# A change to a kernel

A Trainium2 kernel in raw Bass. Each change is traced through the code before it is run; then its result is given, and at the end why.

## The inputs

From the reference program:

~~~python
D_MODEL = 1024
BATCH = 1
SEQ = 512
DEPTH = 1
EPS = 1e-6
HG_HEADS = 8
HG_DK = 128
HG_DV = D_MODEL // HG_HEADS
HG_KW = HG_HEADS * HG_DK
HG_VW = HG_HEADS * HG_DV
HG_CHUNK = 32
CONV_WIDTH = D_MODEL
CONV_K = 31
IN_SIZES = (HG_KW, HG_KW, HG_VW, HG_VW, CONV_WIDTH, CONV_WIDTH, D_MODEL, D_MODEL)
IN_SPLITS = tuple(int(s) for s in np.cumsum(IN_SIZES)[:-1])
N_IN = sum(IN_SIZES)
PEER_HEADS = 8
PEER_NKEYS = 128
PEER_EXPERTS = PEER_NKEYS * PEER_NKEYS
PEER_DQ = 256
PEER_TOPK = 16
PEER_BLOCK = 128
DEPTH_2 = 2
N_MIXERS = 3
HEAD_DIM = 64
BLOCK = 128
D_FF = 4 * D_MODEL
A_HEADS = D_MODEL // HEAD_DIM
A_GROUPS = ((128, 1, 6), (512, 4, 5), (2048, 16, 5))
B_HEADS = D_MODEL // (2 * HEAD_DIM)
C_HEADS = D_MODEL // HEAD_DIM
C_KV_HEADS = 4
C_GROUP = C_HEADS // C_KV_HEADS
GRID_W = 64
ROPE_THETA = 10000.0
AXIS_ROPE_DIM = HEAD_DIM // 2
NUM_BUCKETS = 32
REL_MAX_DISTANCE = 1024
REL_BIAS_HEADS = A_HEADS
_drawn_inputs = setup_inputs
def setup_inputs(seed=0):
    out = dict(first_inputs(seed))
    for name, value in second_inputs(seed + 1).items():
        if name != "x":
            out[name + "_2"] = value
    return out
def setup_inputs(seed=0):
    import zlib
    import numpy as np
    out = dict(_drawn_inputs(seed))
    spreads = {}
    factors = {'ada_b': 2.876,
     'norm1_g': 6.731,
     'hg_norm_g': 8.0,
     'conv_b': 7.927,
     'conv_ln_g': 8.0,
     'conv_ln_b': 8.0,
     'norm2_g': 6.133,
     'norm_mix_g_2': 4.848,
     'norm_final_g_2': 8.237,
     'b_lambda_2': 4.903,
     'b_subln_g_2': 46.441,
     'norm_mlp_g_2': 3.424}
    for name, (base, spread) in spreads.items():
        noise = np.random.default_rng([zlib.crc32(name.encode()), seed]).standard_normal(out[name].shape)
        drawn = base * np.exp(spread * noise) if base else spread * noise
        out[name] = jnp.asarray(drawn.astype(out[name].dtype))
    for name, factor in factors.items():
        out[name] = (out[name] * factor).astype(out[name].dtype)
    return out
~~~

## The kernel

This version passes the check below. Parts that the changes do not touch are left out, as marked.

~~~python
from contextlib import ExitStack, contextmanager
import numpy as np
import concourse.bass as bass
from concourse import mybir
from concourse.alu_op_type import AluOpType as ALU
P = 128
T = 512
D = 1024
KT = D // P
TT = T // P
EPS = 1e-6
HEADS = 8
CONV_K = 31
LEVELS = (64, 32, 16, 8, 4, 2, 1)
# ... lines 15 to 17 left out
A_GROUPS = ((128, 1, 6), (512, 4, 5), (2048, 16, 5))
# ... lines 19 to 23 left out
LOWEST = -3.0e38
STRIP = T + (TT - 1) * P
RING = 4
BANKS = 4
# ... lines 28 to 40 left out
RS_HEAD, RS_LN, RS_B = 1, 9, 15
# ... lines 42 to 44 left out
        self.eng, self.sem, self.count, self.regs = eng, sem, 0, []
    def value(self):
        v = self.count
        for reg, per in self.regs:
# ... lines 49 to 55 left out
    def done(self, ins):
        self.mark(ins)
        self.wait()
    def wait_but_last(self):
        v = self.count - 1
        for reg, per in self.regs:
# ... lines 62 to 72 left out
def build(nc, panels, xT, cols, consts, lmask, keysT, oh, rel, blam, ada_rest, outT, gdram, adram, btab, strips_dram):
# ... lines 74 to 77 left out
    v_, s_, g_, t_ = nc.vector, nc.scalar, nc.gpsimd, nc.tensor
    ctx = ExitStack()
    with ctx:
# ... lines 81 to 87 left out
        def sem(name):
            return ctx.enter_context(nc.semaphore(name))
        ps = ctx.enter_context(nc.psum_tensor("ps", [P, 8, 512], F32))
        hT = sb("hT", [P, KT, T])
        BF16 = mybir.dt.bfloat16
        uT, uT_r = both("uT", [P, KT, T])
        ring, ring_r = both("ring", [P, RING, KT, P])
        high_w = sb("high_w", [P, RING, KT, P], F32R)
        sq, sq_r = both("sq", [P, KT, T])
        st = sb("st", [P, 4, T])
        ms, sr, rt, rstd = (st[:, n, :] for n in range(4))
# ... lines 99 to 105 left out
        with nc.sbuf_tensor("arena", [P, 27520], F32) as arena:
# ... lines 107 to 111 left out
        ident, iota = cst[:, 0:P], cst[:, P:2 * P]
        def view(at, *shape):
            n = int(np.prod(shape))
            a = arena[:, at:at + n]
            if len(shape) == 1:
                return a
            names = "abcd"[:len(shape)]
            return a.rearrange("p (" + " ".join(names) + ") -> p " + " ".join(names),
                               **{names[k]: shape[k] for k in range(1, len(shape))})
# ... lines 121 to 176 left out
        qT, kT = (view(4096 * n, KT, T) for n in range(2))
        qT_r = parts[0]
        vtok = view(8192, TT, D)
        pb = view(12288, 2, 2, TT, T)
        strip = view(20480, 2, STRIP)
        pt = view(22272, 2, TT, T)
        qs = sq[:, 3:5, :]
        ks = sq[:, 5:7, :]
        vf = view(22272, 2, T)
        vs = view(26368, 2, TT, P)
        zs = slot[:, :, 0:A_HEADS * TT].rearrange("p a (b c) -> p a b c", c=TT)
        wg = sb("wg", [P, 3, TT])
        gm = sb("gm", [P, 4, TT])
        nm = sb("nm", [P, 2, TT])
        rz = sb("rz", [P, 2, TT])
        mx = sb("mx", [P, 2, TT])
        zt = sb("zt", [P, 2, TT])
# ... lines 194 to 200 stand in the diff
        bank_free = [sem(f"bank_free{i}") for i in range(BANKS)]
        x_in, c_in, in_ready = sem("x_in"), sem("c_in"), sem("in_ready")
        dve_step, ones_set = sem("dve_step"), sem("ones_set")
        sq_ready, u_ready = sem("sq_ready"), sem("u_ready")
        stat_done, rs_ms, rs_sqrt = sem("stat_done"), sem("rs_ms"), sem("rs_sqrt")
# ... lines 206 to 227 left out
        vt_done, vt_sb = sem("vt_done"), sem("vt_sb")
        g_in = [sem(f"g_in{i}") for i in range(2)]
        hid_ready = [sem(f"hid_ready{i}") for i in range(3)]
        strip_in = [[sem(f"strip_in{s}{i}") for i in range(2)] for s in range(2)]
        att = []
# ... lines 233 to 240 stand in the diff
        def col(name, k=0):
            return cc[:, COLS[name] + k:COLS[name] + k + 1]
        @block.sync
        def _(sp):
            for j in range(RING):
                sp.dma_start(ring[:, j], panels[j]).then_inc(w_slot[j], 16)
            with sp.Fori(0, 8 * Q_END // RING - 1) as i:
# ... lines 248 to 251 left out
            sp.dma_start(outT, sq[:]).then_inc(out_done, 16)
            sp.wait_ge(out_done, 16)
        @block.tensor
        def _(pe):
            not_split = [8 * Q_HEADS]
            def start_panel(q8, j, split, unit=8):
                if unit == 4:
# ... lines 259 to 267 left out
            def panel(q8, j, x, n=T, unit=8, ready=None):
                split = isinstance(x, tuple)
                start_panel(q8, j, split, unit)
                out = ps[:, j % BANKS, 0:n]
                for k in range(KT):
                    if ready:
                        pe.wait_ge(ready[0], ready[1] + k + 1)
                    if split:
                        wh, wl = (w[:, j % RING, k, :] for w in (high_w, ring_r))
                        xh, xl = (part[:, k, :] for part in x)
                        t_.matmul(out, wh, xh, start=(k == 0), stop=False)
                        t_.matmul(out, wh, xl, start=False, stop=False)
                        last = t_.matmul(out, wl, xh, start=False, stop=(k == KT - 1))
                    else:
                        last = t_.matmul(out, ring[:, j % RING, k, :], x[:, k, 0:n], start=(k == 0), stop=(k == KT - 1))
                last.then_inc(gemm_done, 1)
            def panel_tok(q8, j, x):
                start_panel(q8, j, True)
                for tt in range(TT):
                    out = ps[:, j % BANKS, tt * P:(tt + 1) * P]
                    for k in range(KT):
# ... lines 289 to 292 left out
                        last = t_.matmul(out, xh, wl, start=False, stop=(k == KT - 1))
                last.then_inc(gemm_done, 1)
            def stat(idx, tiles, ready, at):
                if idx:
                    pe.wait_ge(rs_ms, idx)
                for k, tile in enumerate(tiles):
                    pe.wait_ge(ready, at + k + 1)
                    last = t_.matmul(ps[:, 4, :], ones[:], tile, start=(k == 0), stop=(k == len(tiles) - 1))
                last.then_inc(stat_done, 1)
            def normed(r):
                return u_ready, KT * r
            def square_sum(r, k):
                if k == 0 and r:
                    pe.wait_ge(rs_ms, RS_NORM[r])
                pe.wait_ge(sq_ready, KT * r + k + 1)
                ins = t_.matmul(ps[:, 4, :], ones[:], sq[:, k, :], start=(k == 0), stop=(k == KT - 1))
                if k == KT - 1:
                    ins.then_inc(stat_done, 1)
# ... lines 311 to 317 left out
            for tab in range(2):
                for half in range(2):
                    last = t_.matmul(ps[0:16, 4 + 2 * tab + half, :], rbs[:], ohs[:, tab, half * 512:half * 512 + 512],
                                     start=True, stop=True)
            last.then_inc(tab_done, 1)
# ... lines 323 to 326 left out
            def ada_columns(bank, sums):
                for o in range(8):
                    last = t_.matmul(ps[:, bank, o:o + 1], sums(o), ones[:, 0:1], start=True, stop=True)
                last.then_inc(ada_done, 1)
# ... lines 331 to 428 left out
            for k in range(KT):
                pe.wait_ge(cv_ready, k + 1)
                last = t_.matmul(ps[:, 6, :], ones[:], cv[:, k, :], start=(k == 0), stop=(k == KT - 1))
            last.then_inc(mean_done, 1)
# ... lines 433 to 447 left out
            for hp in range(16):
                if hp >= 4:
                    pe.wait_ge(sc_sb, hp - 3)
                for tt in range(TT):
                    last = t_.matmul(ps[:, hp % 4, tt * P:(tt + 1) * P], qpeer[:, hp, tt * P:(tt + 1) * P], ky[:, hp, :],
                                     start=True, stop=True)
                last.then_inc(sc_done, 1)
            pe.wait_ge(sc_sb, 16)
            for tt in range(TT):
# ... lines 457 to 460 left out
                for n in range(3):
                    last = t_.transpose(ps[:, 4, n * P:(n + 1) * P], slot[:, n, :], ident)
                last.then_inc(slot_tr, 1)
                with pe.Fori(0, 4) as c:
                    for j in range(4):
                        for par in range(2):
# ... lines 467 to 469 left out
                            for k in range(4):
                                last = t_.matmul(ps[:, 6 + par, k * P:(k + 1) * P], brng[:, 4 * par + k, :],
                                                 arng[:, 4 * par + k, :], start=True, stop=True)
                            last.then_inc(gmm_done, 1)
# ... lines 474 to 500 left out
            with pe.Fori(0, GROUPS // 2 - 1) as i:
# ... lines 502 to 505 left out
            def attention(s, r, q_qkv, q_wo):
                a = att[s]
                norm(r)
                for j in range(16):
                    panel(q_qkv + j // 8, j % 8, (uT_r, sq_r), ready=None if j else normed(r))
                def token_major(j):
# ... lines 512 to 514 left out
                    for tt in range(TT):
                        last = t_.transpose(ps[:, 4 + j % 2, tt * P:(tt + 1) * P], vf[:, j % 2, tt * P:(tt + 1) * P], ident)
                    last.then_inc(vt_done, 1)
                for j in range(8):
                    panel(q_qkv + 2, j, (uT_r, sq_r))
                    if j:
                        token_major(j - 1)
                token_major(7)
# ... lines 523 to 576 stand in the diff
                    logits(0, 0, 0)
                    logits(0, 0, 1)
# ... lines 579 to 599 stand in the diff
            hidden(1, Q_MLP_A, 4)
            attention(1, 5, Q_QKV_B, Q_WO_B)
            norm(6)
            hidden(2, Q_MLP_B, 4)
            norm(7)
        LAST = {1: Q_WOUT, 2: Q_PEER + 31, 4: Q_WO_A, 5: Q_MLP_A + 7, 6: Q_WO_B, 7: Q_MLP_B + 7}
        @block.scalar
        def _(act):
            for dst, src in ((cc[:], cols), (cst[:], consts), (ohs, oh), (rbs[:], rel), (lm, lmask),
                             (lam, blam)):
                act.dma_start(dst, src).then_inc(c_in, 16)
# ... lines 611 to 613 left out
            def high(q8, j):
                if isinstance(q8, int) and 8 * q8 + j >= 8 * Q_END:
                    return
                act.wait_ge(w_slot[j % RING], q8 * 32 + 16 * (j // RING + 1))
                s_.activation(high_w[:, j % RING], ring[:, j % RING], ACT.Copy).then_inc(hi_ready, 1)
            def root(idx, n):
                s_.activation(small[:, 94:95], ones[:, 0:1], ACT.Abs_reciprocal_sqrt).then_inc(warm, 1)
                act.wait_ge(warm, n + 1)
                act.wait_ge(rs_ms, idx + 1)
                s_.activation(rt[:], ms[:], ACT.Abs_reciprocal_sqrt).then_inc(rs_sqrt, 1)
            def square(r, k):
                if k == 0:
                    if r:
                        act.wait_ge(stat_done, RS_NORM[r])
# ... lines 628 to 633 left out
                s_.activation(sq[:, k, :], hT[:, k, :], ACT.Square).then_inc(sq_ready, 1)
# ... lines 635 to 646 left out
            def high_x(r):
                n = KT * SPLIT_NORM[r]
                if r < 2:
                    for k in range(KT):
                        act.wait_ge(upre, n + k + 1)
                        s_.activation(sq[:, k, :], sq[:, k, :], ACT.Identity,
                                      bias=ada[:, 24 * r + k:24 * r + k + 1]).then_inc(shifted, 1)
                for k in range(KT):
# ... lines 655 to 658 left out
                    s_.activation(uT_r[:, k, :], sq[:, k, :], ACT.Copy).then_inc(x_high, 1)
# ... lines 660 to 663 left out
            for n in range(4):
                s_.activation(gtab[:, n // 2, (n % 2) * 512:(n % 2) * 512 + 512], ps[0:16, 4 + n, :], ACT.Copy).then_inc(tab_sb, 1)
# ... lines 666 to 668 left out
            s_.activation(lbt[:, 0:16], lbt[:, 0:16], ACT.Exp).then_inc(lb_sem, 1)
# ... lines 670 to 677 left out
            def head_out(t):
                act.wait_ge(v_free, t * 1 + 3)
                act.wait_ge(og_ready, t * 1 + 2)
                s_.activation(ob[:], ps[:, 6, :], ACT.Copy).then_inc(o_copied, 1)
                act.wait_ge(o_copied, t * 1 + 2)
                s_.activation(osq[:], ob[:], ACT.Square).then_inc(osq_ready, 1)
            def head_root(t):
                act.wait_ge(rs_ms, t * 1 + (RS_HEAD + 1))
                s_.activation(rt[:], ms[:], ACT.Abs_reciprocal_sqrt).then_inc(rs_sqrt, 1)
# ... lines 687 to 835 left out
            def gates(g, par):
                for k in range(8):
                    act.dma_start(gi[:, par, k, :].rearrange("p (a t) -> p a t", a=TT),
                                  gdram[:, bass.ds(g * 8 + k, 1)].rearrange("a i j t -> j (i a) t")).then_inc(g_in[par], 16)
# ... lines 840 to 897 left out
            def attention(s, r, q_qkv):
                a = att[s]
                norm(r)
                def token_major(j):
                    act.wait_ge(vt_done, 8 * s + j + 1)
                    s_.activation(vtok[:, :, j * P:(j + 1) * P], ps[:, 4 + j % 2, :].rearrange("p (a b) -> p a b", a=TT),
                                  ACT.Copy).then_inc(vt_sb, 1)
                for j in range(24):
                    taken(q_qkv, j)
                    if j < 8:
                        ins = s_.activation(qT[:, j, :], ps[:, j % BANKS, :], ACT.Copy, scale=0.125)
                    elif j < 16:
                        ins = s_.activation(kT[:, j - 8, :], ps[:, j % BANKS, :], ACT.Copy)
                    else:
                        if j >= 18:
                            act.wait_ge(vt_done, 8 * s + j - 17)
                        ins = s_.activation(vf[:, j % 2, :], ps[:, j % BANKS, :], ACT.Copy)
                    ins.then_inc(bank_free[j % BANKS], 1)
                    high(q_qkv, j + 3)
                    if j > 16:
                        token_major(j - 17)
                token_major(7)
                if s == 0:
                    act.wait_ge(strips_out, 64)
# ... lines 922 to 957 stand in the diff
                    act.wait_ge(bank_free[b], 2 * (q_qkv + 3))
                act.wait_ge(vt_sb, 8 * s + 8)
                stage(0, 0)
# ... lines 961 to 1007 stand in the diff
            hidden(1, Q_MLP_A, 4)
            act.wait_ge(lb_sem, 3)
            s_.activation(lamc[:, 0:2], lamc[:, 0:2], ACT.Exp).then_inc(lb_sem, 1)
            attention(1, 5, Q_QKV_B)
# ... lines 1012 to 1016 left out
        def _(ve):
# ... lines 1018 to 1022 left out
            def carry_waits():
                ve.sem_inc(carried, 1)
            def newton(idx):
                ve.wait_ge(rs_sqrt, idx * 1 + 1)
                S.done(v_.scalar_tensor_tensor(out=rstd[:], in0=rt[:], scalar=-0.5, in1=rt[:], op0=ALU.mult, op1=ALU.mult))
                S.done(v_.tensor_tensor(rstd[:], rstd[:], ms[:], ALU.mult))
                S.done(v_.scalar_tensor_tensor(out=rstd[:], in0=rstd[:], scalar=1.5, in1=rt[:], op0=ALU.add, op1=ALU.mult))
            def rsqrt(idx, width, bank=4):
                ve.wait_ge(stat_done, idx * 1 + 1)
                v_.tensor_scalar(ms[:], ps[:, bank, :], 1.0 / width, EPS, ALU.mult, ALU.add).then_inc(rs_ms, 1)
                newton(idx)
            def split_to(high, low, src):
                S.done(v_.tensor_scalar(high, src, 1.0, None, ALU.mult))
                return v_.tensor_tensor(low, src, high, ALU.subtract)
            def norm(r, gain):
# ... lines 1038 to 1042 left out
                if r in SPLIT_NORM:
                    for k in range(KT):
                        ve.wait_ge(x_high, KT * SPLIT_NORM[r] + k + 1)
                        v_.tensor_tensor((sq_r if r else ulo)[:, k, :], sq[:, k, :], uT_r[:, k, :], ALU.subtract).then_inc(u_ready, 1)
# ... lines 1047 to 1054 left out
            v_.tensor_tensor(lbt[:, 8:16], l1, lbt[:, 16:24], ALU.subtract).then_inc(lb_sem, 1)
# ... lines 1056 to 1071 left out
            def ada_out(nth, bank):
                ve.wait_ge(ada_done, nth * 1 + 1)
                to = ada[:, 8 * nth:8 * nth + 8] if isinstance(nth, int) else ada[:, bass.ds(nth * 8, 8)]
                v_.tensor_tensor(to, ps[:, bank, 0:8], ada_bias(nth * 8), ALU.add).then_inc(ada_evac, 1)
            ve.wait_ge(silu_c, 1)
            for n in range(16):
                s, k = n // 8, n % 8
                ve.wait_ge(w_slot[n % RING], 16 * (n // RING + 1))
                rows = ring[:, n % RING].rearrange("p a b -> p (a b)")
                if k == 0:
                    ins = v_.tensor_scalar(ada_front[:, s, :], rows, small[:, 0:1], None, ALU.mult)
                else:
                    ve.wait_ge(gemm_done, n)
                    ins = v_.scalar_tensor_tensor(out=ada_front[:, s, :], in0=rows, scalar=small[:, k:k + 1], in1=ada_front[:, s, :],
                                                  op0=ALU.mult, op1=ALU.add)
                ins.then_inc(gemm_done, 1)
# ... lines 1088 to 1248 left out
            def residual(q8, j, gain=None):
# ... lines 1250 to 1253 left out
                else:
                    ins = v_.tensor_tensor(hT[:, j, :], ps[:, j % BANKS, :], hT[:, j, :], ALU.add)
# ... lines 1256 to 1266 left out
            for tt in range(TT):
                for hp in range(16):
                    if tt == 0:
                        ve.wait_ge(sc_sb, hp + 1)
                    ins = best(qpeer[:, hp, tt * P:(tt + 1) * P], srep[:], sc16[:, hp, :], ix16u[:, hp, :])
# ... lines 1272 to 1286 left out
                for s in range(2):
# ... lines 1288 to 1292 left out
                    v_.tensor_reduce(slot[:, s, :], o3, AX.X, ALU.add).then_inc(slot_ready, 1)
                    ve.wait_ge(slot_ready, tt * 3 + (s + 1))
                g3 = slot[:, 2, :].rearrange("p (h k) -> p h k", k=TOPK)
                v_.tensor_tensor(g3, tops[:], tops[:, :, 0:1].broadcast_to([P, PEER_HEADS, TOPK]), ALU.subtract).then_inc(gate_in, 1)
# ... lines 1297 to 1303 left out
                with ve.Fori(0, 16) as i:
                    for par in range(2):
                        ve.wait_ge(gmm_done, i * 2 + (tt * 32 + par + 1))
                        for k in range(4):
                            t = i * 8 + (4 * par + k)
                            ins = v_.tensor_scalar(arng[:, 4 * par + k, :], iota[:], slotT[:, 0, bass.ds(t, 1)],
                                                   slotT[:, 2, bass.ds(t, 1)], ALU.is_equal, ALU.mult)
                            ins = v_.tensor_scalar(brng[:, 4 * par + k, :], iota[:], slotT[:, 1, bass.ds(t, 1)], None, ALU.is_equal)
                        ins.then_inc(hot_ready, 1)
            def tile(s, g, j, par, stored=False):
# ... lines 1314 to 1322 left out
                split_to(hid[par][0][:, j, :], hid[par][1][:, j, :], gel[:, j % 4, :]).then_inc(hid_ready[s], 1)
# ... lines 1324 to 1349 left out
            with S.loop(GROUPS // 2 - 1, 32) as i:
                stored_down(i * 2 + (q + 1), i * 2 + 1, 1)
                stored_down(i * 2 + (q + 2), i * 2 + 2, 0)
            down(0, q + GROUPS - 1)
            norm(2, lambda k: col("final", k))
# ... lines 1355 to 1378 stand in the diff
                    S.mark(v_.tensor_copy(zs[:, 1, sl, :], zt[:, hh, :].unsqueeze(1)))
                def combine_b(n, par):
                    for qt in range(TT):
                        ve.wait_ge(a["p_ready"], n * 8 + (4 + qt + 1))
                        S.mark(v_.reciprocal(rz[:, 0, qt:qt + 1], zt[:, 0, qt:qt + 1]))
                        S.done(v_.reciprocal(rz[:, 1, qt:qt + 1], zt[:, 1, qt:qt + 1]))
                        S.mark(v_.tensor_scalar(pb[:, par, 0, qt, :], pb[:, par, 0, qt, :], rz[:, 0, qt:qt + 1], None, ALU.mult))
                        S.done(v_.tensor_scalar(rz[:, 1, qt:qt + 1], rz[:, 1, qt:qt + 1], lamc[:, 3:4], None, ALU.mult))
                        v_.scalar_tensor_tensor(out=pb[:, par, 0, qt, :], in0=pb[:, par, 1, qt, :], scalar=rz[:, 1, qt:qt + 1],
                                                in1=pb[:, par, 0, qt, :], op0=ALU.mult, op1=ALU.add).then_inc(a["pn_ready"], 1)
                def out_b(u, par):
                    rsqrt(u + RS_B, P, 7)
                    S.done(v_.scalar_tensor_tensor(out=rt[:], in0=sq[:, 1 + par, :], scalar=subc[:, 0:1], in1=rstd[:],
                                                   op0=ALU.mult, op1=ALU.mult))
                    sl = slice(u, u + 1) if isinstance(u, int) else bass.ds(u, 1)
                    split_to(uT_r[:, sl, :], qT_r[:, sl, :], rt.unsqueeze(1)).then_inc(a["oT_ready"], 1)
                if s == 0:
# ... lines 1396 to 1403 stand in the diff
                    S.done(v_.tensor_tensor(zs[:, 0], zs[:, 0], zs[:, 2], ALU.add))
                    S.done(v_.tensor_reduce(gm[:, 0, :], zs[:, 0].rearrange("p h q -> p q h"), AX.X, ALU.max))
                    v_.tensor_tensor(zs[:, 0], zs[:, 0], gm[:, 0, :].unsqueeze(1).broadcast_to([P, A_HEADS, TT]), ALU.subtract).then_inc(a["lse"], 1)
                    ve.wait_ge(a["lse"], 4)
                    h0 = 0
                    for g, (_, _, nh) in enumerate(A_GROUPS):
                        S.done(v_.tensor_reduce(wg[:, g, :], zs[:, 1, h0:h0 + nh, :].rearrange("p h q -> p q h"), AX.X, ALU.add))
                        S.done(v_.tensor_scalar(wg[:, g, :], wg[:, g, :], 1.0 / nh, None, ALU.mult))
                        h0 += nh
                    S.done(v_.tensor_tensor(gm[:, 1, :], wg[:, 0, :], wg[:, 1, :], ALU.add))
                    S.done(v_.tensor_tensor(gm[:, 1, :], gm[:, 1, :], wg[:, 2, :], ALU.add))
# ... lines 1415 to 1430 stand in the diff
                    combine_b(0, 0)
                    with S.loop(3, 58) as i:
                        units(i * 2 + 1, 1, 0)
                        units(i * 2 + 1, 1, 1)
                        combine_b(i * 2 + 1, 1)
                        out_b(i * 2, 0)
                        units(i * 2 + 2, 0, 0)
                        units(i * 2 + 2, 0, 1)
                        combine_b(i * 2 + 2, 0)
                        out_b(i * 2 + 1, 1)
                    units(7, 1, 0)
                    units(7, 1, 1)
# ... lines 1443 to 1451 left out
            S.done(v_.tensor_tensor(lamc[:, 2:3], lamc[:, 1:2], lamc[:, 0:1], ALU.subtract))
            S.done(v_.tensor_scalar(lamc[:, 3:4], lamc[:, 2:3], -LAMBDA_INIT, None, ALU.add))
# ... lines 1454 to 1460 left out
        def _(po):
# ... lines 1462 to 1469 left out
            with po.Fori(0, N_SPLIT // RING) as i:
                for j in range(RING):
                    po.wait_ge(hi_ready, i * RING + (j + 1))
                    g_.tensor_tensor(ring_r[:, j], ring[:, j], high_w[:, j], ALU.subtract).then_inc(lo_ready, 1)
def lay_out(inputs):
# ... lines 1475 to 1479 left out
        up = up.reshape(groups, 8, P, KT, P)
# ... lines 1481 to 1493 left out
    up = f["peer_u"][0].reshape(NKEYS, P, KT, P).transpose(0, 3, 2, 1)
    up, down = (w.reshape(16, 8, P, KT, P) for w in (up, pan(f["peer_v"][0])))
# ... lines 1496 to 1510 left out
    s_, t_ = np.arange(P)[:, None], np.arange(P)[None, :]
# ... lines 1512 to 1523 left out
    for g, (win, dil, nh) in enumerate(A_GROUPS):
# ... lines 1525 to 1552 left out
~~~

## The check

Each version is built for the chip and then run in the instruction-level simulator with its race detector on. The run must end, and the outputs must be finite and agree with the reference within bounds. A version can fail by a data race, a semaphore race, a deadlock, NaN or inf, wrong values, a read of memory that it has not written, or a refusal by the build. The simulator fills memory that was never written with NaN and refuses most reads of bytes that still belong to an earlier tile.

## Change 1, to the kernel above

~~~diff
--- before.py
+++ after.py
@@ -194,7 +194,6 @@
         lbt = sb("lbt", [P, 24])
         lamc = sb("lamc", [P, 4])
         subc = sb("subc", [P, 1])
-        alb = view(12288, 3, T)
         w_slot = [sem(f"w_slot{i}") for i in range(RING)]
         hi_ready, lo_ready = sem("hi_ready"), sem("lo_ready")
         gemm_done = sem("gemm_done")
@@ -233,8 +232,9 @@
         for s in range(2):
             att.append({n: sem(f"{n}_{s}") for n in (
                 "staged", "lg_done", "nm_ready", "p_ready", "pn_ready", "tr_done", "pt_ready", "av_done",
-                "o_ready", "oT_ready", "lse")})
-        al_ready, alb_done, alb_sb = sem("al_ready"), sem("alb_done"), sem("alb_sb")
+                "o_ready", "oT_ready", "lse", "v_staged")})
+        al_ready, alb_done, weighed = sem("al_ready"), sem("alb_done"), sem("weighed")
+        o_high = sem("o_high")
         bsq_ready = sem("bsq_ready")
         out_done, carried = sem("out_done"), sem("carried")
         block = ctx.enter_context(nc.Block())
@@ -523,54 +523,64 @@
                 pe.wait_ge(vt_sb, 8 * s + 8)
                 for b in range(BANKS):
                     pe.wait_ge(bank_free[b], 2 * (q_qkv + 3))
+                def logit(n, par, hh, qt):
+                    if qt == 0:
+                        pe.wait_ge(a["staged"], n * 2 + 2)
+                    if not (isinstance(n, int) and n * 8 + 4 * hh + qt < 4):
+                        pe.wait_ge(a["nm_ready"], n * 8 + (4 * hh + qt - 3))
+                    t_.matmul(ps[:, qt, :], qs[64 * hh:64 * hh + 64, par, qt * P:(qt + 1) * P],
+                              ks[64 * hh:64 * hh + 64, par, :], start=True, stop=True).then_inc(a["lg_done"], 1)
+                def turn(par, src, u, qt):
+                    pe.wait_ge(a["pn_ready"], u * 4 + (qt + 1))
+                    pe.wait_ge(a["pt_ready"], u * 4 + (qt + 1))
+                    for kt in range(TT):
+                        last = t_.transpose(ps[:, 4 + qt % 2, kt * P:(kt + 1) * P],
+                                            pb[:, par, src, qt, kt * P:(kt + 1) * P], ident)
+                    last.then_inc(a["tr_done"], 1)
+                def weighted(n, par, hh, u, kt):
+                    if kt == 0:
+                        pe.wait_ge(a["pt_ready"], u * 4 + 6)
+                        pe.wait_ge(a["o_ready"], u * 1 + 1)
+                        pe.wait_ge(a["v_staged"], n * 1 + 1)
+                    ins = t_.matmul(ps[:, 6 + (hh if s == 0 else 0), :], vs[:, par, kt, :], pt[:, hh if s == 0 else par, kt, :],
+                                    start=(kt == 0), stop=(kt == TT - 1))
+                    if kt == TT - 1:
+                        ins.then_inc(a["av_done"], 1)
                 def logits(n, par, hh):
-                    pe.wait_ge(a["staged"], n * 3 + 3)
                     for qt in range(TT):
-                        if not (isinstance(n, int) and n * 8 + 4 * hh + qt < 4):
-                            pe.wait_ge(a["nm_ready"], n * 8 + (4 * hh + qt - 3))
-                        t_.matmul(ps[:, qt, :], qs[64 * hh:64 * hh + 64, par, qt * P:(qt + 1) * P],
-                                  ks[64 * hh:64 * hh + 64, par, :], start=True, stop=True).then_inc(a["lg_done"], 1)
+                        logit(n, par, hh, qt)
                 def values(n, par, hh, u, src):
                     for qt in range(TT):
-                        pe.wait_ge(a["pn_ready"], u * 4 + (qt + 1))
-                        pe.wait_ge(a["pt_ready"], u * 4 + (qt + 1))
-                        for kt in range(TT):
-                            last = t_.transpose(ps[:, 4 + qt % 2, kt * P:(kt + 1) * P],
-                                                pb[:, par, src, qt, kt * P:(kt + 1) * P], ident)
-                        last.then_inc(a["tr_done"], 1)
-                    pe.wait_ge(a["pt_ready"], u * 4 + 6)
-                    pe.wait_ge(a["o_ready"], u * 1 + 1)
-                    bank = 6 + (hh if s == 0 else 0)
+                        turn(par, src, u, qt)
                     for kt in range(TT):
-                        last = t_.matmul(ps[:, bank, :], vs[:, par, kt, :], pt[:, hh if s == 0 else par, kt, :],
-                                         start=(kt == 0), stop=(kt == TT - 1))
-                    last.then_inc(a["av_done"], 1)
+                        weighted(n, par, hh, u, kt)
+                def quarters(i, c, more=True, before=True):
+                    for qt in range(TT):
+                        if more:
+                            logit(i * 2 + (c + 1) // 2, (c + 1) // 2 % 2, (c + 1) % 2, qt)
+                        if before:
+                            weighted(i * 2 + (c - 1) // 2, (c - 1) // 2 % 2, (c - 1) % 2, i * 4 + (c - 1), qt)
+                        turn(c // 2 % 2, c % 2, i * 4 + c, qt)
                 def bstat(u):
                     pe.wait_ge(rs_ms, u * 1 + RS_B)
                     pe.wait_ge(bsq_ready, u * 1 + 1)
                     t_.matmul(ps[:, 7, :], ones[:], sq[:, 0, :], start=True, stop=True).then_inc(stat_done, 1)
                 if s == 0:
                     logits(0, 0, 0)
+                    quarters(0, 0, before=False)
                     with pe.Fori(0, 3) as i:
-                        logits(i * 2, 0, 1)
-                        values(i * 2, 0, 0, i * 4, 0)
-                        logits(i * 2 + 1, 1, 0)
-                        values(i * 2, 0, 1, i * 4 + 1, 1)
-                        logits(i * 2 + 1, 1, 1)
-                        values(i * 2 + 1, 1, 0, i * 4 + 2, 0)
-                        logits(i * 2 + 2, 0, 0)
-                        values(i * 2 + 1, 1, 1, i * 4 + 3, 1)
-                    logits(6, 0, 1)
-                    values(6, 0, 0, 12, 0)
-                    logits(7, 1, 0)
-                    values(6, 0, 1, 13, 1)
-                    logits(7, 1, 1)
-                    values(7, 1, 0, 14, 0)
-                    values(7, 1, 1, 15, 1)
+                        for c in range(1, 5):
+                            quarters(i, c)
+                    quarters(3, 1)
+                    quarters(3, 2)
+                    quarters(3, 3, more=False)
+                    for kt in range(TT):
+                        weighted(7, 1, 1, 15, kt)
                     pe.wait_ge(al_ready, 1)
+                    pe.wait_ge(a["o_ready"], 18)
                     for g in range(3):
                         for qt in range(TT):
-                            last = t_.matmul(ps[:, g, qt * P:(qt + 1) * P], wg[:, g, qt:qt + 1].to_broadcast([P, P]), ident,
+                            last = t_.matmul(ps[:, 5 + g, qt * P:(qt + 1) * P], wg[:, g, qt:qt + 1].to_broadcast([P, P]), ident,
                                              start=True, stop=True)
                     last.then_inc(alb_done, 1)
                 else:
@@ -579,21 +589,20 @@
                     with pe.Fori(0, 3) as i:
                         logits(i * 2 + 1, 1, 0)
                         logits(i * 2 + 1, 1, 1)
-                        values(None, 0, 0, i * 2, 0)
+                        values(i * 2, 0, 0, i * 2, 0)
                         bstat(i * 2)
                         logits(i * 2 + 2, 0, 0)
                         logits(i * 2 + 2, 0, 1)
-                        values(None, 1, 0, i * 2 + 1, 0)
+                        values(i * 2 + 1, 1, 0, i * 2 + 1, 0)
                         bstat(i * 2 + 1)
                     logits(7, 1, 0)
                     logits(7, 1, 1)
-                    values(None, 0, 0, 6, 0)
+                    values(6, 0, 0, 6, 0)
                     bstat(6)
-                    values(None, 1, 0, 7, 0)
+                    values(7, 1, 0, 7, 0)
                     bstat(7)
-                pe.wait_ge(a["oT_ready"], 8)
                 for j in range(8):
-                    panel(q_wo, j, (uT_r, qT_r))
+                    panel(q_wo, j, (uT_r, qT_r), ready=None if j else (a["oT_ready"], 0))
                     behind(4 if s == 0 else 6, j)
             attention(0, 3, Q_QKV_A, Q_WO_A)
             norm(4)
@@ -922,36 +931,59 @@
                 def strips(u, hh):
                     act.dma_start(strip[:, hh:hh + 1, :], strips_dram[bass.ds(u + s * A_HEADS, 1)].rearrange("u p y -> p u y"))\
                        .then_inc(strip_in[s][hh], 16)
+                def exp(n, par, hh, qt):
+                    act.wait_ge(a["nm_ready"], n * 8 + (4 * hh + qt + 1))
+                    s_.activation(pb[:, par, hh, qt, :], pb[:, par, hh, qt, :], ACT.Exp, bias=nm[:, hh, qt:qt + 1],
+                                  accum_out=zt[:, hh, qt:qt + 1]).then_inc(a["p_ready"], 1)
+                def turned(to, u, qt):
+                    act.wait_ge(a["tr_done"], u * 4 + (qt + 1))
+                    s_.activation(pt[:, to, :, qt * P:(qt + 1) * P],
+                                  ps[:, 4 + qt % 2, :].rearrange("p (a b) -> p a b", a=TT), ACT.Copy).then_inc(a["pt_ready"], 1)
                 def exps(n, par, hh, more=True):
                     for qt in range(TT):
-                        act.wait_ge(a["nm_ready"], n * 8 + (4 * hh + qt + 1))
-                        s_.activation(pb[:, par, hh, qt, :], pb[:, par, hh, qt, :], ACT.Exp, bias=nm[:, hh, qt:qt + 1],
-                                      accum_out=zt[:, hh, qt:qt + 1]).then_inc(a["p_ready"], 1)
+                        exp(n, par, hh, qt)
                     if more:
                         strips(n * 2 + (hh + 2), hh)
-                def values(n, par, hh, u):
+                def out_a(n, hh, u):
+                    act.wait_ge(a["av_done"], u * 1 + 1)
+                    rows = slice(64 * hh, 64 * hh + 64)
+                    s_.activation(qT[rows, bass.ds(n, 1), :] if not isinstance(n, int) else qT[rows, n:n + 1, :],
+                                  ps[rows, 6 + hh, :], ACT.Copy).then_inc(a["o_ready"], 1)
+                def values_b(par, u):
                     for qt in range(TT):
-                        act.wait_ge(a["tr_done"], u * 4 + (qt + 1))
-                        s_.activation(pt[:, hh if s == 0 else par, :, qt * P:(qt + 1) * P],
-                                      ps[:, 4 + qt % 2, :].rearrange("p (a b) -> p a b", a=TT), ACT.Copy).then_inc(a["pt_ready"], 1)
+                        turned(par, u, qt)
                     act.wait_ge(a["av_done"], u * 1 + 1)
-                    if s == 0:
-                        rows = slice(64 * hh, 64 * hh + 64)
-                        s_.activation(qT[rows, bass.ds(n, 1), :] if not isinstance(n, int) else qT[rows, n:n + 1, :],
-                                      ps[rows, 6 + hh, :], ACT.Copy).then_inc(a["o_ready"], 1)
-                    else:
-                        s_.activation(sq[:, 1 + par, :], ps[:, 6, :], ACT.Copy).then_inc(a["o_ready"], 1)
-                        act.wait_ge(a["o_ready"], u * 1 + 2)
-                        act.wait_ge(stat_done, u * 1 + RS_B)
-                        s_.activation(sq[:, 0, :], sq[:, 1 + par, :], ACT.Square).then_inc(bsq_ready, 1)
-                        act.wait_ge(rs_ms, u * 1 + (RS_B + 1))
-                        s_.activation(rt[:], ms[:], ACT.Abs_reciprocal_sqrt).then_inc(rs_sqrt, 1)
-                def stage(n, par):
+                    s_.activation(sq[:, 1 + par, :], ps[:, 6, :], ACT.Copy).then_inc(a["o_ready"], 1)
+                    act.wait_ge(a["o_ready"], u * 1 + 2)
+                    act.wait_ge(stat_done, u * 1 + RS_B)
+                    s_.activation(sq[:, 0, :], sq[:, 1 + par, :], ACT.Square).then_inc(bsq_ready, 1)
+                    act.wait_ge(rs_ms, u * 1 + (RS_B + 1))
+                    s_.activation(rt[:], ms[:], ACT.Abs_reciprocal_sqrt).then_inc(rs_sqrt, 1)
+                def stage_qk(n, par):
                     sl = slice(n, n + 1) if isinstance(n, int) else bass.ds(n, 1)
                     s_.activation(qs[:, par:par + 1, :], qT[:, sl, :], ACT.Copy).then_inc(a["staged"], 1)
                     s_.activation(ks[:, par:par + 1, :], kT[:, sl, :], ACT.Copy).then_inc(a["staged"], 1)
+                def stage_v(n, par):
                     vsl = slice(n * P, n * P + P) if isinstance(n, int) else bass.ds(n * P, P)
-                    s_.activation(vs[:, par], vtok[:, :, vsl], ACT.Copy).then_inc(a["staged"], 1)
+                    s_.activation(vs[:, par], vtok[:, :, vsl], ACT.Copy).then_inc(a["v_staged"], 1)
+                def stage(n, par):
+                    stage_qk(n, par)
+                    stage_v(n, par)
+                def quarters(i, c, more=True, fetch_more=True, old=True, staging=True):
+                    n, u = i * 2 + c // 2, i * 4 + c
+                    for qt in range(TT):
+                        if more:
+                            exp(i * 2 + (c + 1) // 2, (c + 1) // 2 % 2, (c + 1) % 2, qt)
+                        if qt == 0 and old:
+                            out_a(i * 2 + (c - 2) // 2, c % 2, i * 4 + (c - 2))
+                        turned(c % 2, u, qt)
+                        if qt == 1 and staging:
+                            if c % 2:
+                                stage_v(i * 2 + (c + 1) // 2, (c + 1) // 2 % 2)
+                            else:
+                                stage_qk(i * 2 + c // 2 + 1, (c // 2 + 1) % 2)
+                    if more and fetch_more:
+                        strips(i * 4 + (c + 3), (c + 1) % 2)
                 strips(0, 0)
                 strips(1, 1)
                 for b in range(BANKS):
@@ -961,47 +993,40 @@
                 stage(1, 1)
                 if s == 0:
                     exps(0, 0, 0)
-                    with act.Fori(0, 3) as i:
-                        exps(i * 2, 0, 1)
-                        values(i * 2, 0, 0, i * 4)
-                        exps(i * 2 + 1, 1, 0)
-                        values(i * 2, 0, 1, i * 4 + 1)
-                        stage(i * 2 + 2, 0)
-                        exps(i * 2 + 1, 1, 1)
-                        values(i * 2 + 1, 1, 0, i * 4 + 2)
-                        exps(i * 2 + 2, 0, 0)
-                        values(i * 2 + 1, 1, 1, i * 4 + 3)
-                        stage(i * 2 + 3, 1)
-                    exps(6, 0, 1)
-                    values(6, 0, 0, 12)
-                    exps(7, 1, 0, more=False)
-                    values(6, 0, 1, 13)
-                    exps(7, 1, 1, more=False)
-                    values(7, 1, 0, 14)
-                    values(7, 1, 1, 15)
+                    quarters(0, 0, old=False, staging=False)
+                    quarters(0, 1, old=False, staging=False)
+                    with act.Fori(0, 2) as i:
+                        for c in range(2, 6):
+                            quarters(i, c)
+                    for c in range(2, 6):
+                        quarters(2, c, fetch_more=c < 5)
+                    quarters(3, 2, fetch_more=False, staging=False)
+                    quarters(3, 3, more=False, staging=False)
                     act.wait_ge(a["lse"], 1)
                     s_.activation(zs[:, 2], zs[:, 1], ACT.Ln).then_inc(a["lse"], 1)
+                    out_a(7, 0, 14)
                     act.wait_ge(a["lse"], 3)
                     s_.activation(zs[:, 1], zs[:, 0], ACT.Exp).then_inc(a["lse"], 1)
-                    act.wait_ge(alb_done, 1)
-                    for g in range(3):
-                        s_.activation(alb[:, g, :], ps[:, g, :], ACT.Copy).then_inc(alb_sb, 1)
+                    out_a(7, 1, 15)
+                    for k in range(KT):
+                        act.wait_ge(weighed, k + 1)
+                        s_.activation(uT_r[:, k, :], qT[:, k, :], ACT.Copy).then_inc(o_high, 1)
                 else:
                     exps(0, 0, 0)
                     exps(0, 0, 1)
                     with act.Fori(0, 3) as i:
                         exps(i * 2 + 1, 1, 0)
                         exps(i * 2 + 1, 1, 1)
-                        values(None, 0, 0, i * 2)
+                        values_b(0, i * 2)
                         stage(i * 2 + 2, 0)
                         exps(i * 2 + 2, 0, 0)
                         exps(i * 2 + 2, 0, 1)
-                        values(None, 1, 0, i * 2 + 1)
+                        values_b(1, i * 2 + 1)
                         stage(i * 2 + 3, 1)
                     exps(7, 1, 0, more=False)
                     exps(7, 1, 1, more=False)
-                    values(None, 0, 0, 6)
-                    values(None, 1, 0, 7)
+                    values_b(0, 6)
+                    values_b(1, 7)
             attention(0, 3, Q_QKV_A)
             last_before(4, Q_WO_A)
             norm(4)
@@ -1355,24 +1380,34 @@
             def attention(s, r):
                 a = att[s]
                 norm(r, lambda k: col("mix0" if s == 0 else "mix1", k))
-                def units(n, par, hh):
+                def strip_wait(n, hh):
                     if isinstance(n, int):
                         ve.wait_ge(strip_in[s][hh], 16 * (n + 1))
                     else:
                         ve.wait_ge(strip_in[s][hh], n * 16 + 16)
+                def unit(n, par, hh, qt):
+                    ve.wait_ge(a["lg_done"], n * 8 + (4 * hh + qt + 1))
+                    carry_waits()
+                    S.done(v_.tensor_tensor_reduce(out=pb[:, par, hh, qt, :], in0=ps[:, qt, :],
+                                                   in1=strip[:, hh, P * (3 - qt):P * (3 - qt) + T], scale=1.0, scalar=LOWEST,
+                                                   op0=ALU.add, op1=ALU.max, accum_out=mx[:, hh, qt:qt + 1]))
+                    v_.tensor_scalar(nm[:, hh, qt:qt + 1], mx[:, hh, qt:qt + 1], -1.0, None, ALU.mult).then_inc(a["nm_ready"], 1)
+                def units(n, par, hh):
+                    strip_wait(n, hh)
                     for qt in range(TT):
-                        ve.wait_ge(a["lg_done"], n * 8 + (4 * hh + qt + 1))
-                        carry_waits()
-                        S.done(v_.tensor_tensor_reduce(out=pb[:, par, hh, qt, :], in0=ps[:, qt, :],
-                                                       in1=strip[:, hh, P * (3 - qt):P * (3 - qt) + T], scale=1.0, scalar=LOWEST,
-                                                       op0=ALU.add, op1=ALU.max, accum_out=mx[:, hh, qt:qt + 1]))
-                        v_.tensor_scalar(nm[:, hh, qt:qt + 1], mx[:, hh, qt:qt + 1], -1.0, None, ALU.mult).then_inc(a["nm_ready"], 1)
-                def scale_a(n, par, hh):
+                        unit(n, par, hh, qt)
+                def scale(n, par, hh, qt):
+                    ve.wait_ge(a["p_ready"], n * 8 + (4 * hh + qt + 1))
+                    S.done(v_.reciprocal(rz[:, hh, qt:qt + 1], zt[:, hh, qt:qt + 1]))
+                    v_.tensor_scalar(pb[:, par, hh, qt, :], pb[:, par, hh, qt, :], rz[:, hh, qt:qt + 1], None,
+                                     ALU.mult).then_inc(a["pn_ready"], 1)
+                def head_a(n, par, hh):
+                    strip_wait(n, hh)
                     for qt in range(TT):
-                        ve.wait_ge(a["p_ready"], n * 8 + (4 * hh + qt + 1))
-                        S.done(v_.reciprocal(rz[:, hh, qt:qt + 1], zt[:, hh, qt:qt + 1]))
-                        v_.tensor_scalar(pb[:, par, hh, qt, :], pb[:, par, hh, qt, :], rz[:, hh, qt:qt + 1], None,
-                                         ALU.mult).then_inc(a["pn_ready"], 1)
+                        unit(n, par, hh, qt)
+                        if qt:
+                            scale(n, par, hh, qt - 1)
+                    scale(n, par, hh, TT - 1)
                     h = n * 2 + hh
                     sl = slice(h, h + 1) if isinstance(h, int) else bass.ds(h, 1)
                     v_.tensor_copy(zs[:, 0, sl, :], mx[:, hh, :].unsqueeze(1))
@@ -1396,8 +1431,7 @@
                     with S.loop(4, 4 * 9) as i:
                         for par in range(2):
                             for hh in range(2):
-                                units(i * 2 + par, par, hh)
-                                scale_a(i * 2 + par, par, hh)
+                                head_a(i * 2 + par, par, hh)
                     S.wait()
                     ve.sem_inc(a["lse"], 1)
                     ve.wait_ge(a["lse"], 2)
@@ -1415,16 +1449,21 @@
                     S.done(v_.reciprocal(gm[:, 2, :], gm[:, 1, :]))
                     S.done(v_.tensor_scalar(gm[:, 2, :], gm[:, 2, :], float(len(A_GROUPS)), None, ALU.mult))
                     v_.tensor_tensor(wg[:], wg[:], gm[:, 2, :].unsqueeze(1).broadcast_to([P, 3, TT]), ALU.mult).then_inc(al_ready, 1)
-                    ve.wait_ge(alb_sb, 3)
+                    ve.wait_ge(alb_done, 1)
                     ve.wait_ge(a["o_ready"], 18)
-                    h = 0
-                    for g, (_, _, nh) in enumerate(A_GROUPS):
-                        for _ in range(nh):
-                            rows = slice(64 * (h % 2), 64 * (h % 2) + 64)
-                            S.done(v_.tensor_tensor(qT[rows, h // 2, :], qT[rows, h // 2, :], alb[rows, g, :], ALU.mult))
-                            if h % 2:
-                                split_to(uT_r[:, h // 2, :], qT_r[:, h // 2, :], qT[:, h // 2, :]).then_inc(a["oT_ready"], 1)
-                            h += 1
+                    group_of = [g for g, (_, _, nh) in enumerate(A_GROUPS) for _ in range(nh)]
+                    for k in range(KT):
+                        g0, g1 = group_of[2 * k], group_of[2 * k + 1]
+                        if g0 == g1:
+                            v_.tensor_tensor(qT[:, k, :], qT[:, k, :], ps[:, 5 + g0, :], ALU.mult).then_inc(weighed, 1)
+                        else:
+                            v_.tensor_tensor(qT[0:64, k, :], qT[0:64, k, :], ps[0:64, 5 + g0, :], ALU.mult)
+                            v_.tensor_tensor(qT[64:P, k, :], qT[64:P, k, :], ps[64:P, 5 + g1, :], ALU.mult).then_inc(weighed, 1)
+                        if k:
+                            ve.wait_ge(o_high, k)
+                            v_.tensor_tensor(qT_r[:, k - 1, :], qT[:, k - 1, :], uT_r[:, k - 1, :], ALU.subtract).then_inc(a["oT_ready"], 1)
+                    ve.wait_ge(o_high, KT)
+                    v_.tensor_tensor(qT_r[:, 7, :], qT[:, 7, :], uT_r[:, 7, :], ALU.subtract).then_inc(a["oT_ready"], 1)
                 else:
                     units(0, 0, 0)
                     units(0, 0, 1)
~~~

### Trace

1. Hunks in order.
- `alb` view removed. `v_staged`, `weighed` and `o_high` added, `alb_sb` removed.
- PE: `logit`, `turn`, `weighted` and `quarters` interleave three heads, using banks 0-3, 4/5 and 6/7. The alpha broadcast moves from banks 0-2 to 5-7. Panel 0 waits on `oT_ready` tile by tile.
- ACT: exp, evacuation, `out_a` and staging are re-sliced, and ACT writes `uT_r`.
- DVE: `head_a` runs `scale` one quarter behind `unit`. The weighing reads PSUM directly and writes `qT`, `qT_r`.

2. Unit coverage.
- PE runs c=0, then i=0..2 with c=1..4 (units 1..12), then 13, 14, 15, and a final `weighted(7, 1, 1, 15, kt)`.
- ACT runs 0, 1, then i=0,1 with c=2..5 (2..9), i=2 (10..13), then 14 and 15.
- At i=1, c=4, PE does logit unit 9 (n=4, par 0, hh 1), weighted unit 7 (n=3, par 1, hh 1) and turn unit 8 (par 0, src 0). The indices agree with unit = 2n+hh and par = n%2.

3. Staging counts.
- `staged` now rises by 2 per n, and the wait is `n * 2 + 2`. `v_staged` rises by 1, and the wait is `n * 1 + 1`.
- `stage_qk` runs at c=2 (n=2,4,6) and c=4 (n=3,5,7); `stage_v` at c=3 and c=5 for the same n.
- Logit unit 4 is in PE c=3, after ACT c=2 staged n=2. Weighted unit 4 is in PE i=1, c=1, after `stage_v(2)` at ACT c=3. No wait lacks its increment.

4. Can `stage_qk(2, 0)` overwrite `qs`/`ks` still being read by unit 0 or 1? At ACT c=2, qt=1, `exp` of unit 3 has waited `nm_ready` 13 and 14. DVE raised those after every logit of units 0..2, so the reads are over. For n=3 at c=4, exp of unit 5 covers units 2 and 3.

5. Can `stage_v(2, 0)` overwrite `vs[:, 0]` under weighted unit 1? At c=3, qt=0, `out_a` for unit 1 waits `av_done` 2, one quarter before the staging. At c=5 it waits for unit 3. Ordered.

6. `pt` has two slots. `turned(c % 2, u, 0)` overwrites the slot of unit c-2. `out_a(... i * 4 + (c - 2))` precedes it at qt=0 and waits `av_done` for that unit. Units 0 and 1 have no predecessor. Unit 14 follows `out_a` 12 and unit 15 follows `out_a` 13. This closes the largest reuse risk in the loop.

7. PSUM banks.
- Turn waits `pt_ready` u*4+qt+1. Weighted needs u*4+6 once four evacuations exist, so the start value is 2, and each turn waits for the evacuation two before it, which used the same bank.
- Weighted unit u waits `o_ready` u+1. The total of 18 after 16 outputs gives a start of 2, so output u-2, the same bank, is evacuated.
- Logit unit h, qt waits `nm_ready` 4h+qt-3, the DVE read of the prior unit in that bank.
- Accumulating groups in bank 6 or 7 are interrupted only by matmuls in other banks, so their bits survive `start`.

8. Deadlock trace for h=5, PE c=4.
- PE: logit(5,0), weighted(3,0), turn(4,0), logit(5,1). Weighted needs `pt_ready` 18, met by ACT's four evacuations of unit 3, and `o_ready` 4, met by outputs 0 and 1.
- ACT: exp(5,0), then `out_a` 2 whose `av_done` 3 came at the end of PE c=3, then turned(4,0), exp(5,1).
- DVE: unit(5,0), unit(5,1), scale(5,0). Unit(5,1) needs logit(5,1), which needs only turn(4,0), whose `pn_ready` came with head 4. Scale(5,0) needs exp(5,0), already reachable.
- Later quarters repeat this: turn(4,2) needs evacuation (4,0), and ACT issues it before exp(5,2). No cycle.

9. DVE buffers.
- `pb` for head h was last read by turn of h-4. `lg_done` for h comes after turn(h-2) on PE, and the Trainium skill's page "TensorE: Matmul & The Clock Gate" says matmuls complete in program order.
- `nm` and `zt` for hh were consumed by exp and scale of h-2.
- Marks per head are 4+4+1=9, matching `S.loop(4, 4 * 9)`.

10. Strips. After exp of unit c+1, ACT loads head c+3 into slot (c+1)%2. The initial loads are 0,1,2, then c=0 loads 3. The last is i=2, c=4, head 15. Each slot gets 8 loads, and DVE waits `n * 16 + 16`. `nm_ready` follows each strip read.

11. Tail of s=0.
- DVE raises `lse` to 1, ACT Ln to 2, DVE to 3, with `out_a(7, 0, 14)` between. It needs `av_done` 15 from `quarters(3, 3)`. PE's weighted 15 needs `o_ready` 16, met by output 13. ACT Exp gives 4, then `out_a` 15.
- PE waits `al_ready` and `o_ready` 18, so banks 5-7 are free: the unit 15, qt=3 evacuation of bank 5 precedes `out_a` 15 on ACT.
- Removing `alb` also removes the old banks 0-2 evacuation. Panel 0 now writes bank 0, while the broadcast lives in 5-7.

12. The weighing.
- Each multiply has one PSUM and one SBUF input and an fp32 SBUF output, as the Trainium skill's "PSUM — Partial Sum Buffer" permits.
- Groups are heads 0-5, 6-10 and 11-15, so only k=5 mixes (10 in g1, 11 in g2). Both halves start at matching partitions, 0 or 64.
- The first half carries no increment. Does ACT's `weighed` 6 cover it? The two writes are consecutive on DVE, a strict FIFO queue; each next op starts only after the previous pipe empties unless unheld. The second starts at quadrant 2 where the first's output started at 0, so it is held until the first finishes, by the model in "VectorE: DVE Perf Modes". Covered.
- ACT copies tile k after `weighed` k+1. DVE subtracts after `o_high` k, so its read of `qT` is ordered through ACT. The tail waits `o_high` 8. `oT_ready` totals 8.

13. Panel 0 tile waits are 1..8. Panels 1-7 follow it on PE and inherit them. `behind` uses bank 4 after a whole panel, as `square_sum` shows. In s=1, `out_b` increments `oT_ready` in u order, and `weighted` with n=u waits `v_staged` n+1, met because each `stage` precedes the corresponding unit.

14. Left-out lines: the region behind `parts[0]`, `behind`, `last_before` and the total of semaphores. The printed lines add three semaphores net and no SBUF. `uT_r` was last read by the qkv panels, which ACT passed through when evacuating their banks.

15. No fault found. The riskiest new access is `turned` overwriting `pt[:, c % 2]`, closed by the `av_done` wait in `out_a` ahead of it at qt=0. Next is the ACT/DVE hand-off on `qT` and `uT_r`, closed by `weighed` and `o_high`. The forecast is that the version passes.

Verdict before the run: it passes the check (chance of passing: 85 in 100).

### Result

The version passed the check. It also gave the right result on a Trainium2 chip.

## Why change 1 passed

A near version failed with a data race:

~~~text
RaceCondition: Single-core race (core 0)
WRITE(arena) without proper synchronization with prior op WRITE(arena) that updates strip_in00 to 144, but this WRITE only waited on strip_in00 >= 128. Both are SDMA packets (numbered per (queue, engine) ring, over the whole run, in the order their producers registered them): prior is packets on HWDGE queue of Activation (qActDynamicHW) engines 0,1,2,3,4,5,6,7,8,9,10,11,12,13,14,15 (#461 on engine 0); current is packets on HWDGE queue of Activation (qActDynamicHW) engines 0,1,2,3,4,5,6,7,8,9,10,11,12,13,14,15 (#462 on engine 0): same ring (engine 0), but no packet from #461 up to (not includin [cut]
[cut]
~~~

From that version to this one:

~~~diff
--- before.py
+++ after.py
@@ -996,7 +996,9 @@
                     quarters(0, 0, old=False, staging=False)
                     quarters(0, 1, old=False, staging=False)
-                    with act.Fori(0, 3) as i:
+                    with act.Fori(0, 2) as i:
                         for c in range(2, 6):
-                            quarters(i, c, fetch_more=True)
+                            quarters(i, c)
+                    for c in range(2, 6):
+                        quarters(2, c, fetch_more=c < 5)
                     quarters(3, 2, fetch_more=False, staging=False)
                     quarters(3, 3, more=False, staging=False)
~~~

The easiest place to break was the strip prefetch at the end of ACT's unrolled sequence. `quarters` issues `strips(i * 4 + (c + 3), (c + 1) % 2)`. With i=2, c=4 this loads head 15. With c=5 it would ask for head 16 in slot 0, after all sixteen heads have a strip. `quarters(2, c, fetch_more=c < 5)` suppresses it.

Slot 0 then receives heads 0, 2, up to 14: eight loads, so `strip_in00` ends at 128. DVE's last wait there, at n=7, is `n * 16 + 16` = 128, so every load is awaited.

The near version ran `act.Fori(0, 3)` with `fetch_more=True`. Its ninth slot-0 load raised `strip_in00` to 144, which no strip wait covers. The message says exactly this: the prior write updates to 144, and the later arena write waited only for 128. The later write is likely `strips(0, 0)` of the second attention, which refills slot 0 under another semaphore; the message does not name the instruction.

The deciding rule, from the message and the Trainium skill's DMA page: sharing a queue or ring does not order two DMAs that write the same bytes; await the earlier one's full completion count.

The rest holds by `out_a` before `turned` for `pt`, and by `weighed` and `o_high` for the output hand-off.

The trace in hindsight. Step 10 decided it: the last fetch is head 15 and each slot gets 8 loads, which match DVE's final wait of 128. It did not name the suppressed c=5 fetch or follow slot 0 into the second attention.

Step 8 is false in "which needs only turn(4,0)". `logit` for unit 5, qt=1 also waits `nm_ready` 18, which DVE's unit 4, qt=1 supplies; `turn` for unit 4, qt=0 waits `pt_ready` 17 besides `pn_ready`, supplied by the evacuation of unit 3, qt=2. Both come earlier, so no cycle arises.

The start value of 2 in step 7 was inferred from the totals; steps 13 and 14 leaned on left-out lines for `behind` and the `parts[0]` region. The simulator pass and the correct chip result leave no failure seen there.

To carry over. When a prefetching loop is re-sliced or partly unrolled, count the loads per slot against the consumer's last wait, and check that the final iteration issues no load that nothing awaits before the slot is refilled under another semaphore.
